# A change to a kernel

A Trainium2 kernel in raw Bass for eight cores. Each change is traced through the code before it is run; then its result is given, and at the end why.

## The inputs

From the reference program:

~~~python
D_MODEL = 1024
BATCH = 8
SEQ = 4096
DEPTH = 1
EPS = 1e-6
D_FF = 2816
CONV_CH = D_MODEL
CONV_WIDTH = 31
HEAD_DIM = 64
N_Q_HEADS = 16
N_KV_HEADS = 4
GROUP = N_Q_HEADS // N_KV_HEADS
WINDOW = 128
BLOCK = WINDOW
N_BUCKETS = 32
MAX_DISTANCE = 128
Q_W = N_Q_HEADS * HEAD_DIM
KV_W = N_KV_HEADS * HEAD_DIM
SPLITS = (2 * CONV_CH, Q_W, KV_W, KV_W, D_MODEL, D_MODEL)
IN_W = sum(SPLITS)
kernel_name = "hybrid_conformer_conv_swa_sink_macaron"
def setup_inputs(seed: int = 0) -> dict:
    key = jax.random.key(seed)
    ks = jax.random.split(key, 24)
    f32 = jnp.float32
    def w(k, shape, fan_in):
        return jax.random.normal(k, shape, f32) * (fan_in ** -0.5)
    def gain(k, n):
        return jnp.ones((n,), f32) + 0.01 * jax.random.normal(k, (n,), f32)
    return {
        "x": jax.random.normal(ks[0], (BATCH, SEQ, D_MODEL), f32),
        "ffn1_norm": gain(ks[1], D_MODEL),
        "ffn1_w_in": w(ks[2], (D_MODEL, 2 * D_FF), D_MODEL),
        "ffn1_w_out": w(ks[3], (D_FF, D_MODEL), D_FF),
        "mix_norm": gain(ks[4], D_MODEL),
        "w_in": w(ks[5], (D_MODEL, IN_W), D_MODEL),
        "conv_dw_kernel": w(ks[6], (CONV_WIDTH, CONV_CH), CONV_WIDTH),
        "conv_dw_bias": 0.01 * jax.random.normal(ks[7], (CONV_CH,), f32),
        "conv_ln_g": gain(ks[8], CONV_CH),
        "conv_ln_b": 0.01 * jax.random.normal(ks[9], (CONV_CH,), f32),
        "conv_w_proj": w(ks[10], (CONV_CH, D_MODEL), CONV_CH),
        "q_norm": gain(ks[11], HEAD_DIM),
        "k_norm": gain(ks[12], HEAD_DIM),
        "attn_sinks": jax.random.normal(ks[13], (N_Q_HEADS,), f32),
        "rel_bias": 0.1 * jax.random.normal(ks[14], (N_BUCKETS, N_Q_HEADS), f32),
        "attn_w_o": w(ks[15], (Q_W, D_MODEL), Q_W),
        "w_out": w(ks[16], (D_MODEL, D_MODEL), D_MODEL),
        "ffn2_norm": gain(ks[17], D_MODEL),
        "ffn2_w_in": w(ks[18], (D_MODEL, 2 * D_FF), D_MODEL),
        "ffn2_w_out": w(ks[19], (D_FF, D_MODEL), D_FF),
    }
~~~

## The kernel

This version passes the check below. Parts that the changes do not touch are left out, as marked.

~~~python
import math
from contextlib import ExitStack
import numpy as np
import concourse.bass as bass
import concourse.mybir as mybir
from concourse.bass_utils import run_bass_kernel_spmd
F32 = mybir.dt.float32
BF16 = mybir.dt.bfloat16
AF = mybir.ActivationFunctionType
ALU = mybir.AluOpType
S = 4096
D = 1024
DFF = 2816
FC = DFF // 128
KC = D // 128
EPS = 1e-6
CW = 31
T = 512
NT = S // T
QS = [(0, 6), (6, 12), (12, 17), (17, 22)]
NSLOT = 11
KB = 1024
FIRST = """p00 p01 t00 p02 t01 p03 t02 p10 t03 u00 p11 p12 u01 p13 t10 t11 t12 t13 u10 u11 u02 p20 u12 p21 t20 u03 p22 u13 t21 p23 u04 t22 u14
           t23 u20 p30 u05 t30 u21 p31 p32 u15 t31 u22 t32 p33 u23 u24 t33 u25 u30 u31 u32 u33 u34 u35"""
def ffn_steps(k):
    steps = []
    pend = None
    for s in range(2):
        for q, (f0, f1) in enumerate(QS):
            if k == 0 and s == 0 and q == 0:
                for w in FIRST.split():
                    i, n = int(w[1]), int(w[2])
                    steps.append(({"p": "pre", "t": "turn", "u": "up"}[w[0]], 0, 0, i, n))
                steps += [("down", 0, 0, i, 0) for i in range(4)]
                continue
            for i in range(4):
                steps += [("up", s, q, i, f) for f in range(f0, f1)]
                if pend is not None:
                    steps.append(pend)
                pend = ("down", s, q, i, 0)
    steps.append(pend)
    return steps
def norms_after(s, q, i):
    jobs = []
    if q == 3:
        jobs.append(("fin", s, i))
        if s == 0 and i > 0:
            jobs.append(("mk", 1, i - 1))
    if (s, q, i) == (1, 0, 0):
        jobs.append(("mk", 1, 3))
    return jobs
def conv_steps():
    def mix(one, other):
        out = []
        for n in range(max(len(one), len(other))):
            out += one[n:n + 1] + other[n:n + 1]
        return out
    def four(what, s, c):
        return [(what, s, c, i) for i in range(4)]
    seq = four("glu", 0, 0) + four("gate", 0, 0)
    for c in range(1, 8):
        seq += four("glu", 0, c) + mix(four("gate", 0, c), four("conv", 0, c - 1))
    seq += mix(four("glu", 1, 0), four("conv", 0, 7))
    seq += mix(four("gate", 1, 0), [("ln", 0, 0, 2), ("ln", 0, 2, 4)])
    seq += mix(four("glu", 1, 1), [("ln", 0, 4, 5), ("ln", 0, 5, 6)])
    seq += mix(four("gate", 1, 1), [("ln", 0, 6, 8), ("ln", 0, 8, 10)])
    seq += mix(four("glu", 1, 2), [("ln", 0, 10, 11), ("ln", 0, 11, 12)])
    seq += mix(four("gate", 1, 2), [("ln", 0, 12, 14), ("ln", 0, 14, 16)])
    convs = [("conv", 1, c, G) for c in range(8) for G in range(4)]
    ahead = [1, 1, 1, 2, 1, 2, 1, 2, 1, 2, 1, 2, 1, 1, 2, 1, 1, 2, 1, 1]
    for n in range(20):
        seq.append(("glu", 1, 3 + n // 4, n % 4))
        for _ in range(ahead[n]):
            seq.append(convs.pop(0))
    seq += mix(four("gate", 1, 3), convs)
    for k in range(4):
        seq += mix(four("gate", 1, 4 + k), [("ln", 1, 4 * k, 4 * k + 2), ("ln", 1, 4 * k + 2, 4 * k + 4)])
    return seq
def att_steps():
    fill = [
# ... lines 81 to 88 left out
    ]
    steps = [("q", 0, 8), ("q", 0, 0), ("b", 0, 8), ("q", 0, 1), ("b", 0, 0), ("v", 0, 0), ("v", 0, 1), ("b", 0, 1), ("q", 0, 2),
             ("q", 0, 3), ("b", 0, 2), ("q", 0, 9), ("b", 0, 3), ("q", 0, 4), ("b", 0, 9), ("q", 0, 5), ("b", 0, 4), ("q", 0, 6),
             ("b", 0, 5), ("q", 0, 7), ("b", 0, 6), ("v", 0, 2), ("b", 0, 7), ("v", 0, 3)]
    last = None
    for t in range(NT):
        for k in range(8):
            steps.append(("sc", t, k))
            for part in range(2):
                for w in fill[k][part].split():
                    if w[0] in "qbv" and t + 1 < NT:
                        steps.append((w[0], t + 1, int(w[1:])))
                    back = t - 2 if w[0] == "o" and k == 0 else t - 1
                    if w[0] in "mo" and back >= 0:
                        steps.append((w[0], back, 2 * int(w[1]) + int(w[2])))
                if part == 0 and last is not None:
                    steps.append(("av",) + last)
            last = (t, k)
    steps.append(("av",) + last)
    steps += [("o", NT - 2, x) for x in range(4, 8)]
    tail_m = [("m", NT - 1, x) for x in range(16)]
    tail_o = [("o", NT - 1, x) for x in range(8)]
    return steps, tail_m, tail_o
def build():
    nc = bass.Bass("TRN2", target_bir_lowering=False, dynamic_dma_scratch_size=8192)
    es = ExitStack()
    def din(name, shape, dtype=F32):
        return nc.dram_tensor(name, shape, dtype, kind="ExternalInput").ap()
    def scr(name, shape, dtype):
        return nc.dram_tensor(name, shape, dtype).ap()
    x_d = din("x", [S, D])
    wu_d = [din("w1u", [FC, 128, 2048])]
    wd_d = [din("w1d", [FC, 128, D])]
    wu_d.append(din("w2u", [FC, 128, 2048]))
    wd_d.append(din("w2d", [FC, 128, D]))
    wb_d = din("wb", [16, 128, 2048])
    wq_d = din("wq", [6, 128, 2048])
# ... lines 126 to 139 left out
    out_d = nc.dram_tensor("out", [S, D], F32, kind="ExternalOutput").ap()
# ... lines 141 to 148 left out
    def buf(name, kb, shape, dtype):
        off = base + int(kb * KB)
        n = int(np.prod(shape)) * (4 if dtype == F32 else 2)
        assert off % 64 == 0 and off + n <= nc.sbuf_usable_end, (name, off + n)
        return nc.alloc_sbuf_tensor_at(name, [128] + list(shape), dtype, offset=off)
    gA = buf("gA", 0, [D], F32)
    gB = buf("gB", 4, [D], F32)
    xb = [buf("x%d" % i, 8 + 4 * i, [D], F32) for i in range(16)]
    hA = [buf("hA%d" % i, 72 + 8 * i, [KC, T], BF16) for i in range(4)]
    hid = [buf("hid%d" % i, [104, 110, 198][i], [6, T], BF16) for i in range(3)]
# ... lines 159 to 161 left out
    ident = buf("ident", 170, [128], BF16)
    xnA = [buf("xnA%d" % i, 182 + 2 * i, [D], BF16) for i in range(4)]
    xnH = [buf("xnH%d" % i, 206 + 2 * i, [D], BF16) for i in range(4)]
    tfA = [[buf("tfA%d_%d" % (k, i), o, [T], F32) for i, o in enumerate(offs)]
           for k, offs in enumerate(([190, 192, 194, 196], [194, 196, 204, 206]))]
    junkA = buf("junkA", 204, [D], BF16)
    hs = [hA, [hA[3], hA[1], hA[0], hA[2]]]
    hidr = [hid, [hid[2], hid[1], hid[0]]]
# ... lines 170 to 183 left out
    EB = [buf("EB%d" % i, 194 + 6 * i, [3, T], F32) for i in range(2)]
# ... lines 185 to 189 left out
    wQ = [buf("wQ%d" % i, [116, 120, 124, 128, 144, 148][i], [KC, 256], BF16) for i in range(6)]
    sq = [buf("sq%d" % i, 160 + i, [T], BF16) for i in range(3)]
    rs = [buf("rs%d" % i, 163 + 2 * i, [T], F32) for i in range(3)]
    et = [buf("et%d" % i, 169 + 3 * i, [3, T], BF16) for i in range(2)]
# ... lines 194 to 215 left out
    ps = es.enter_context(nc.psum_tensor("ps", [128, 8, 512], F32))
    def sem(name):
        return es.enter_context(nc.semaphore("s_" + name))
    def sems(name, n):
        return [sem("%s%d" % (name, i)) for i in range(n)]
    tp_done, upa_done, upb_done, dn_done = sem("tp"), sem("upa"), sem("upb"), sem("dn")
    glug_done, glua_done, gate_done, conv_done = sem("glug"), sem("glua"), sem("gate"), sem("conv")
# ... lines 223 to 225 left out
    expd, qsq, rln, rsq, dln, den = [sem(n) for n in ("expd", "qsq", "rln", "rsq", "dln", "den")]
    hdve, mul, res, rsd, xnd = sem("hdve"), sem("mul"), sem("res"), sem("rsd"), sem("xnd")
    glud, cevd, std, agd, rvd, n1d, lnd, cst = [sem(n) for n in ("glud", "cevd", "std", "agd", "rvd", "n1d", "lnd", "cst")]
    qnd, vbd, mrg, dadd, od, ores = [sem(n) for n in ("qnd", "vbd", "mrg", "dadd", "od", "ores")]
    toepd, ptd, mgd, pcst, epd, vpd = [sem(n) for n in ("toepd", "ptd", "mgd", "pcst", "epd", "vpd")]
    x_dma, wu_dma, wd_dma = sems("x", 16), sems("wu", NSLOT), sems("wd", NSLOT)
    xo_dma, xt_dma = sems("xo", 4), sems("xt", 4)
    hB_dma, wG_dma, wS_dma, kk_dma = sems("hB", 5), sems("wG", 4), sems("wS", 3), sems("kk", 2)
    zo_dma, zi_dma, sig_dma, so_dma = sems("zo", 2), sems("zi", 4), sems("sig", 6), sems("so", 7)
    hM_dma, wQ_dma, wM_dma, wO_dma = sems("hM", 2), sem("wQ"), sem("wM"), sem("wO")
    cact_dma, sg_dma, xM_dma, xo3_dma = sems("cact", 2), sems("sgl", 6), sems("xM", 5), sems("xo3", 2)
    eb_dma = sem("eb")
    cast_dma, gain_dma, const_dma, ln_dma = [sem(n) for n in ("cast", "gain", "const", "ln")]
    F = [ffn_steps(0), ffn_steps(1)]
    UP, DN = {}, {}
    for k in range(2):
        for what, s, q, i, f in F[k]:
            if what == "up":
                UP[k, s, i, f] = len(UP) + 1
            elif what == "down":
                DN[k, s, q, i] = 8 * (len(DN) + 1)
    HIDPREV = {}
    for k in range(2):
        order = [(s, q, i) for s in range(2) for q in range(4) for i in range(4)]
        ring = [-1 if k == 0 and u == 0 else (u - 1 if k == 0 and u < 4 else (u - 4 if k == 0 else u) % 3) for u in range(32)]
        for u, key in enumerate(order):
            old = [v for v in range(u) if ring[v] == ring[u]]
            HIDPREV[(k,) + key] = (ring[u], DN[(k,) + order[old[-1]]] if old else 0)
    NRM = {}
    for i in range(4):
        for tb in range(4):
            NRM["st", 0, i, tb] = len(NRM) + 1
    for what, s, q, i, f in F[0]:
        if what == "down":
            for tag, s1, i1 in norms_after(s, q, i):
                for tb in range(4):
                    NRM[tag, s1, i1, tb] = len(NRM) + 1
    CONV = conv_steps()
    ACTN, TFFREE, SIG = {}, [], {}
    last_of = [None] * 6
    for what, s, c, i in CONV:
        for j in range({"glu": 1, "gate": 2}.get(what, 0)):
            n = len(TFFREE)
            TFFREE.append(last_of[n % 6])
            g = (8 * s + c) * 4 + i
            if what == "glu":
                ACTN["glu", g] = n
                last_of[n % 6] = (glud, g + 1)
            else:
                ACTN["gate", 2 * g + j] = n
                SIG[n % 6] = SIG.get(n % 6, 0) + 16
                SIG["tile", 4 * s + i, 2 * c + j] = (n % 6, SIG[n % 6])
                last_of[n % 6] = (sig_dma[n % 6], SIG[n % 6])
    ATT, TAIL_M, TAIL_O = att_steps()
    MIX = ATT + F[1][:2] + TAIL_M + F[1][2:4] + TAIL_O + F[1][4:]
    RUN = {"sc": 0.5, "av": 1.0, "q": 1.75, "b": 0.3, "v": 0.9, "m": 1.75, "o": 1.75}
    STAY = {"sc": 2.8, "av": 4.5, "q": 7.0, "b": 1.2, "v": 1.5, "m": 1.5, "o": 1.5}
    NUM, BK, cnt, now, until = {}, {}, {}, 0.0, [0.0] * 8
    for st in MIX:
        if st[0] in ("up", "down"):
            continue
        cnt[st[0]] = cnt.get(st[0], 0) + 1
        NUM[st] = cnt[st[0]]
        if st[0] in "mo" and st[1] == NT - 1:
            BK[st] = [4 + (cnt["m"] + cnt.get("o", 0)) % 4]
            continue
        BK[st] = sorted(range(8), key=lambda b: until[b])[:{"sc": 4, "av": 2}.get(st[0], 1)]
        now = max([now] + [until[b] for b in BK[st]]) + RUN[st[0]]
# ... lines 294 to 297 left out
    for t in range(NT):
        for tb in range(4):
            NRM["op", t, tb] = len(NRM) + 1
    XM, used = {}, [0] * 5
    for t in range(NT):
        for tb in range(4):
# ... lines 304 to 306 left out
    def wait_all(e, some, value):
        for s_ in some:
            e.wait_ge(s_, value)
    def conv_out(e):
        for sl in range(7):
            e.wait_ge(so_dma[sl], 16 * ((6 if sl == 0 else 5 if sl < 3 else 0) + (3 if sl < 2 else 2)))
    def tensor(e):
        held = {}
        def room(b):
            if b in held:
                e.wait_ge(*held[b])
        def mm8(out, lhs, rhs, n=KC):
            for j in range(n):
                inst = e.matmul(out, lhs(j), rhs(j), start=j == 0, stop=j == n - 1)
            return inst
        def turn(i, tb):
            m = 4 * i + tb
            for q in range(2):
                b = 4 + 2 * q + tb % 2
                room(b)
                e.wait_ge(xnd, m + 1)
                for k in range(4):
                    inst = e.matmul(ps[:, b, 128 * k:128 * k + 128], xnA[m % 4][:, 512 * q + 128 * k:512 * q + 128 * k + 128], ident[:],
                                    start=True, stop=True)
                inst.then_inc(tp_done, 1)
                held[b] = ((hact, hdve)[q], m + 1)
        def ffn(k, steps):
            for what, s, q, i, f in steps:
                f0, f1 = QS[q]
                if what == "turn":
                    turn(i, f)
                elif what == "up":
                    n, sl, h = UP[k, s, i, f], slots[k][f % NSLOT], hs[k][i]
                    if f == 0 and k == 1:
                        e.wait_ge(xt_dma[i], 64 + 16 * (s + 1))
                    elif f == 0 and s == 0:
                        e.wait_ge(hact, 4 * i + 4)
                        e.wait_ge(hdve, 4 * i + 4)
                    elif f == 0:
                        wait_all(e, xt_dma, 16 * (i + 1))
                    if i == 0:
                        e.wait_ge(wu_dma[sl], 16 * (4 * k + 2 * s + f // NSLOT + 1))
                    for b, c0, done, free in (((n - 1) % 2, 0, upa_done, silu), (2 + (n - 1) % 2, 128, upb_done, mul)):
                        room(b)
                        mm8(ps[:, b, :], lambda kc: wup[sl][:, kc, c0:c0 + 128], lambda kc: h[:, kc, :]).then_inc(done, 1)
                        held[b] = (free, n)
                elif what == "down":
                    r = HIDPREV[k, s, q, i][0]
                    hd = hidX if r < 0 else hidr[k][r]
                    e.wait_ge(mul, UP[k, s, i, f1 - 1])
                    if i == 0:
                        for f in range(f0, f1):
                            e.wait_ge(wd_dma[slots[k][f % NSLOT]], 16 * (4 * k + 2 * s + f // NSLOT + 1))
                    for tb in range(4):
                        for hf in range(2):
                            n = DN[k, s, q, i] - 7 + 2 * tb + hf
                            b = 4 + (n - 1) % 4
                            room(b)
                            mm8(ps[:, b, :], lambda j: hd[:, j, 128 * tb:128 * tb + 128],
                                lambda j: wdn[slots[k][(f0 + j) % NSLOT]][:, 512 * hf:512 * hf + 512], f1 - f0).then_inc(dn_done, 1)
                            held[b] = (res, n)
        e.wait_ge(cast_dma, 16)
        ffn(0, F[0])
        for what, s, c, i in CONV:
# ... lines 371 to 410 left out
        for st in MIX:
            what, t, u = st[:3]
            if what in ("up", "down"):
                ffn(1, [st])
                continue
            n, bk = NUM[st], BK[st]
            for b in bk:
# ... lines 418 to 426 left out
            elif what == "b":
                e.wait_ge(qsq, n)
                e.matmul(ps[:, bk[0], :], bones[:], sq[(n - 1) % 3][:], start=True, stop=True).then_inc(b_done, 1)
                held[bk[0]] = (rln, n)
            elif what == "v":
# ... lines 432 to 454 left out
            elif what == "av":
# ... lines 456 to 460 left out
                def lhs(w, i, k, rr):
                    return ones[rr, :] if w else vb[rr, k, 64 * (2 * p + i):64 * (2 * p + i) + 64]
                for w in range(2):
                    for hf in range(lo, 2):
                        for i in range(2):
                            e.matmul(ps[64 * i:64 * i + 64, bk[hf], 256 * w:256 * w + 256], lhs(w, i, keys[hf], slice(None)),
                                     p_[:, i, 256 * hf:256 * hf + 256], start=w == 0, stop=w == 1 and hf not in rows)
                for w in range(2):
                    for i in range(2):
# ... lines 470 to 495 left out
    def scalar(e):
        def square(x, junk, n):
            if n > 16:
                e.wait_ge(xnd, n - 16)
            if n > 1:
                e.wait_ge(sqd, n - 1)
            e.activation(out=junk, in_=x, func=AF.Square, scale=1.0 / 32, accum_out=ssum[:, (n - 1) % 16:(n - 1) % 16 + 1]).then_inc(sqd, 1)
        def turn(i, tb):
            e.wait_ge(tp_done, 2 * (4 * i + tb) + 1)
            e.activation(out=hs[0][i][:, 0:4, 128 * tb:128 * tb + 128], in_=ps[:, 4 + tb % 2, :].rearrange("p (k t) -> p k t", k=4),
                         func=AF.Copy).then_inc(hact, 1)
        def ffn(k, steps):
            for what, s, q, i, f in steps:
                if what == "pre":
                    e.wait_ge(x_dma[4 * i + f], 16)
                    square(xb[4 * i + f][:], junkA[:], 4 * i + f + 1)
                elif what == "turn":
                    turn(i, f)
                elif what == "up":
                    n = UP[k, s, i, f]
                    e.wait_ge(upa_done, n)
                    if k == 1 and n == UP[1, 0, 0, 0]:
                        e.wait_ge(ptd, 3 * 64)
                    if n > 4:
                        e.wait_ge(mul, n - 4)
                    e.activation(out=tfA[k][(n - 1) % 4][:], in_=ps[:, (n - 1) % 2, :], func=AF.Silu).then_inc(silu, 1)
                elif what == "down" and k == 0:
                    for tag, s1, i1 in norms_after(s, q, i):
                        for tb in range(4):
                            b = 4 * i1 + tb
                            if tag == "fin":
                                e.wait_ge(res, DN[k, s, q, i] - 6 + 2 * tb)
                            else:
                                e.wait_ge(x_dma[b], 48)
                            square(xb[b][:], junkA[:], NRM[tag, s1, i1, tb])
        ffn(0, F[0])
        wait_all(e, xo_dma, 16 * 8)
        for what, s, c, i in CONV:
            g = 8 * s + c
            if what == "glu":
                n = ACTN["glu", 4 * g + i]
                e.wait_ge(glug_done, 4 * g + i + 1)
                if TFFREE[n]:
                    e.wait_ge(*TFFREE[n])
                e.activation(out=tfB[n % 6][:], in_=ps[:, n % 3, :], func=AF.Tanh, scale=0.5).then_inc(tanh, 1)
            elif what == "gate":
                for j in range(2):
                    n = ACTN["gate", 2 * (4 * g + i) + j]
                    e.wait_ge(gate_done, 2 * (4 * g + i) + j + 1)
                    if TFFREE[n]:
                        e.wait_ge(*TFFREE[n])
                    e.activation(out=tfB[n % 6][:], in_=ps[:, n % 3, :], func=AF.Tanh, scale=0.5).then_inc(tanh, 1)
                if (g, i) == (7, 3):
                    e.wait_ge(eb_dma, 32)
                    for j in range(2):
                        for k in range(3):
                            e.activation(out=EB[j][:, k, :], in_=EB[j][:, k, :], func=AF.Exp).then_inc(ebx, 1)
                    e.wait_ge(const_dma, 48)
                    e.activation(out=snk[:], in_=snk[:], func=AF.Exp).then_inc(ebx, 1)
            elif what == "ln":
# ... lines 556 to 563 left out
        for idx, st in enumerate(MIX):
# ... lines 565 to 572 left out
            elif late[0] == "o" and late[2] % 2:
# ... lines 574 to 576 left out
                if m > 1:
                    e.wait_ge(xo3_dma[m % 2], 16 * (m // 2))
                square(xM[XM[t, tb][0]][:], xnM[m % 2][:], NRM["op", t, tb])
            what, t, u = st[:3]
            if what in ("up", "down"):
                ffn(1, [st])
            elif what == "q":
                n = NUM[st]
                e.wait_ge(q_done, n)
                if n > 3:
                    e.wait_ge(b_done, n - 3)
                e.activation(out=sq[(n - 1) % 3][:], in_=ps[:, BK[st][0], :], func=AF.Square).then_inc(qsq, 1)
            elif what == "b":
                n = NUM[st]
# ... lines 591 to 601 left out
                e_ = et[(n - 1) % 2]
                e.wait_ge(sc_done, n)
                if n == 1:
                    conv_out(e)
                if n > 2:
                    e.wait_ge(ptd, 3 * (n - 2))
                for i in range(2):
                    e.activation(out=e_[:, i, 256 * lo:T], in_=ps[:, bk[i], 256 * lo:T], func=AF.Exp).then_inc(expd, 1)
                for i in range(2):
                    e.activation(out=e_[mp, 2, 256 * i:256 * i + 256], in_=ps[mp, bk[2 + i], 0:256], func=AF.Exp).then_inc(expd, 1)
    def vector(e):
        def normed(x, gain, out, n):
            e.wait_ge(rsd, n)
            c = slice((n - 1) % 16, (n - 1) % 16 + 1)
            e.scalar_tensor_tensor(out=out, in0=x, scalar=rstd[:, c], in1=gain, op0=ALU.mult, op1=ALU.mult).then_inc(xnd, 1)
        def turn(i, tb):
            e.wait_ge(tp_done, 2 * (4 * i + tb) + 2)
            e.tensor_copy(out=hs[0][i][:, 4:8, 128 * tb:128 * tb + 128],
                          in_=ps[:, 6 + tb % 2, :].rearrange("p (k t) -> p k t", k=4)).then_inc(hdve, 1)
        def ffn(k, steps):
            for what, s, q, i, f in steps:
                f0, f1 = QS[q]
                if what == "pre":
                    m = 4 * i + f
                    if m > 3:
                        e.wait_ge(tp_done, 2 * (m - 3))
                    normed(xb[m][:], gA[:], xnA[m % 4][:], m + 1)
                elif what == "turn":
                    turn(i, f)
                elif what == "up":
                    n = UP[k, s, i, f]
                    r, freed = HIDPREV[k, s, q, i]
                    hd = hidX if r < 0 else hidr[k][r]
                    e.wait_ge(upb_done, n)
                    e.wait_ge(silu, n)
                    if f == f0 and freed:
                        e.wait_ge(dn_done, freed)
                    e.tensor_tensor(out=hd[:, f - f0, :], in0=ps[:, 2 + (n - 1) % 2, :], in1=tfA[k][(n - 1) % 4][:], op=ALU.mult).then_inc(mul, 1)
                elif what == "down":
                    jobs = norms_after(s, q, i) if k == 0 else []
                    fin = jobs and jobs[0][0] == "fin"
                    def store_norm(tb):
                        n, m = NRM["fin", s, i, tb], 16 * s + 4 * i + tb
                        if m > 3:
                            e.wait_ge(xo_dma[m % 4], 16 * (m // 4))
                        if m == 0:
                            e.wait_ge(const_dma, 48)
                        normed(xb[4 * i + tb][:], gB[:], xnA[m % 4][:], n)
                    for tb in range(4):
                        xt = xb[4 * i + tb]
                        if q == 0:
                            e.wait_ge(x_dma[4 * i + tb], 16 + 32 * s + 64 * k)
                        for hf in range(2):
                            n = DN[k, s, q, i] - 7 + 2 * tb + hf
                            e.wait_ge(dn_done, n)
                            if q:
                                e.wait_ge(res, DN[k, s, q - 1, i] - 7 + 2 * tb + hf)
                            xv = xt[:, 512 * hf:512 * hf + 512]
                            e.scalar_tensor_tensor(out=xv, in0=ps[:, 4 + (n - 1) % 4, :], scalar=0.5, in1=xv, op0=ALU.mult, op1=ALU.add).then_inc(res, 1)
                        if fin and tb:
                            store_norm(tb - 1)
                    if fin:
                        e.wait_ge(res, DN[k, s, q, i])
                        store_norm(3)
                    for tag, s1, i1 in jobs:
                        if tag == "mk":
                            for tb in range(4):
                                m = 4 * i1 + tb
                                if m > 3:
                                    e.wait_ge(xt_dma[m % 4], 16 * (m // 4))
                                normed(xb[m][:], gA[:], xnH[m % 4][:], NRM["mk", s1, i1, tb])
        e.wait_ge(gain_dma, 16)
        ffn(0, F[0][:F[0].index(("up", 0, 1, 2, 6))])
        e.wait_ge(pcst, 3)
        e.memset(bones[0:64, 0:64], 1.0).then_inc(cst, 1)
        e.memset(bones[64:128, 64:128], 1.0).then_inc(cst, 1)
        e.wait_ge(const_dma, 48)
        e.tensor_scalar_mul(out=qkg[:, 1:2], in0=qkg[:, 1:2], scalar1=8.0).then_inc(cst, 1)
        ffn(0, F[0][F[0].index(("up", 0, 1, 2, 6)):])
        def stats(s, r, j):
            e.wait_ge(cevd, 32 * s + 16 + 16 * j)
            if j == 0 and s == 1:
                e.wait_ge(agd, r + 1)
            e.bn_stats(out=bst[r][:, 6 * j:6 * j + 6], in_=y[:, r, 512 * j:512 * j + 512]).then_inc(std, 1)
        n_ln = 0
        for what, s, c, i in CONV:
            g = 8 * s + c
            if what == "glu":
                zf, n = zfm[c % 2], ACTN["glu", 4 * g + i]
                if g > 1 and i == 0:
                    e.wait_ge(zo_dma[c % 2], 16 * (g // 2))
                e.wait_ge(tanh, n + 1)
# ... lines 694 to 696 left out
            elif what == "conv":
                n, ch = 4 * g + i, 128 * c + 32 * i
                if n == 0:
                    wait_all(e, x_dma, 64)
                    e.wait_ge(ln_dma, 48)
                    e.tensor_scalar_mul(out=cbias[:], in0=cbias[:], scalar1=2.0).then_inc(cst, 1)
# ... lines 703 to 732 left out
        for idx, st in enumerate(MIX):
# ... lines 734 to 750 left out
            late = MIX[idx - 6] if idx > 5 else ("",)
            if late[0] != "o" or late[1] == NT - 1:
                late = MIX[idx - 3] if idx > 2 and MIX[idx - 3][1] == NT - 1 else ("",)
            if late[0] == "o" and late[2] % 2:
                t, tb = late[1], late[2] // 2
                n = NRM["op", t, tb]
                if (t, tb) == (0, 0):
                    e.wait_ge(gain_dma, 32)
                normed(xM[XM[t, tb][0]][:], gC[:], xnM[(4 * t + tb) % 2][:], n)
            what, t, u = st[:3]
            if what in ("up", "down"):
                ffn(1, [st])
            elif what == "v":
# ... lines 764 to 783 left out
                if hf == 0:
                    e.wait_ge(xM_dma[kx], 16 * (2 * use + 1))
                xv = xM[kx][:, 512 * hf:512 * hf + 512]
                e.scalar_tensor_tensor(out=xv, in0=ps[:, BK[st][0], :], scalar=0.5, in1=xv, op0=ALU.mult, op1=ALU.add).then_inc(ores, 1)
    def gpsimd(e):
        def load_up(k, s, f):
            sl = slots[k][f % NSLOT]
            e.dma_start(out=wup[sl][:], in_=wu_d[k][f].rearrange("p (k n) -> p k n", n=256)).then_inc(wu_dma[sl], 16)
        def load_dn(k, s, f):
            sl = slots[k][f % NSLOT]
            e.dma_start(out=wdn[sl][:], in_=wd_d[k][f]).then_inc(wd_dma[sl], 16)
        def rsqrt(n):
            e.wait_ge(sqd, n)
            c = slice((n - 1) % 16, (n - 1) % 16 + 1)
            e.tensor_scalar(out=ssum[:, c], in0=ssum[:, c], scalar1=EPS, scalar2=None, op0=ALU.add).then_inc(epd, 1)
            e.wait_ge(epd, n)
            e.tensor_tensor(out=rstd[:, c], in0=ssum[:, c], in1=mh[:, 0:1], op=ALU.pow).then_inc(rsd, 1)
        def after(s, f):
            return (s, f + NSLOT) if f < NSLOT else (s + 1, f - NSLOT)
        def ffn(k, steps):
            for what, s, q, i, f in steps:
                f0, f1 = QS[q]
                if what == "up" and i == 3 and after(s, f)[0] < 2 and (s, q) != (0, 3):
                    e.wait_ge(upb_done, UP[k, s, i, f])
                    load_up(k, *after(s, f))
                elif what == "down":
                    if i == 3 and after(s, f0)[0] < 2 and (s, q) != (0, 3):
                        e.wait_ge(dn_done, DN[k, s, q, i])
                        for f in range(f0, f1):
                            if after(s, f)[0] < 2:
                                load_dn(k, *after(s, f))
                    for tag, s1, i1 in norms_after(s, q, i) if k == 0 else []:
                        for tb in range(4):
                            rsqrt(NRM[tag, s1, i1, tb])
                    if (s, q, i) == (1, 0, 0):
                        wait_all(e, xt_dma, 64 if k == 0 else 96)
                        for f in range(QS[3][0], QS[3][1]):
                            load_up(k, 1, f - NSLOT)
                            load_dn(k, 1, f - NSLOT)
        e.dma_start(out=ident[:], in_=eye_d).then_inc(cast_dma, 16)
        e.memset(mh[:], -0.5).then_inc(pcst, 1)
        e.wait_ge(pcst, 1)
        rsqrt(1)
        load_up(0, 0, 0)
        rsqrt(2)
        rsqrt(3)
        load_up(0, 0, 1)
        for n in range(4, 7):
            rsqrt(n)
        for f in range(2, 6):
            load_up(0, 0, f)
        for n in range(7, 17):
            rsqrt(n)
        for f in range(6):
            load_dn(0, 0, f)
        e.memset(ones[:], 1.0).then_inc(pcst, 1)
        e.memset(bones[:], 0.0).then_inc(pcst, 1)
        e.wait_ge(upb_done, UP[0, 0, 3, 5])
        for f in range(6, 10):
            load_up(0, 0, f)
            load_dn(0, 0, f)
        e.wait_ge(dn_done, DN[0, 0, 0, 0])
        load_up(0, 0, 10)
        load_dn(0, 0, 10)
        for f in range(11, 17):
            load_up(0, 0, f)
        e.dma_start(out=cmask[:], in_=cmask_d).then_inc(cast_dma, 16)
        e.wait_ge(dn_done, DN[0, 0, 0, 3])
        for f in range(11, 17):
            load_dn(0, 0, f)
        rest = F[0].index(("up", 0, 1, 0, 6))
        cut = F[0].index(("down", 1, 2, 3, 0)) + 1
        ffn(0, F[0][rest:cut])
        def load_pair(dst, src, done):
            e.dma_start(out=dst, in_=src.rearrange("p (k n) -> p k n", n=256)).then_inc(done, 16)
        e.wait_ge(dn_done, DN[0, 1, 2, 3])
        for k in range(2):
            load_pair(wG[k][:], wb_d[k], wG_dma[k])
            load_pair(wS[k][:], wb_d[8 + k], wS_dma[k])
        ffn(0, F[0][cut:])
        e.wait_ge(dn_done, DN[0, 1, 3, 3])
        e.dma_start(out=kk[0][:], in_=kk_d[0]).then_inc(kk_dma[0], 16)
        for b in zsh:
# ... lines 867 to 869 left out
        for what, s, c, i in CONV:
# ... lines 871 to 918 left out
        for idx, st in enumerate(MIX[:len(ATT) + 4 + 16 + 8 + 2]):
            late = MIX[idx - 1] if idx else ("",)
            if late[0] == "m" and late[2] % 2:
                t, fc = late[1], late[2] // 2
                X = 16 * t + 2 * fc
# ... lines 924 to 964 left out
    def sync(e):
        def row(dst, src, done):
            e.dma_start(out=dst, in_=src.partition_broadcast(128)).then_inc(done, 16)
        def load_x(src, s, i):
            for tb in range(4):
                r0, b = (4 * s + i) * T + tb * 128, 4 * i + tb
                e.dma_start(out=xb[b][:], in_=src[r0:r0 + 128, :]).then_inc(x_dma[b], 16)
                if src is x_d and (s, i, tb) == (0, 0, 0):
                    row(gA[:], g1_d, gain_dma)
        def load_turned(dst, src, t, done):
            e.dma_start_transpose(out=dst, in_=src[t * T:(t + 1) * T, :]).then_inc(done, 16)
# ... lines 976 to 982 left out
        row(gB[:], g2_d, const_dma)
        e.dma_start(out=qkg[:], in_=qkg_d).then_inc(const_dma, 16)
        e.dma_start(out=snk[:], in_=snk_d).then_inc(const_dma, 16)
        def hB_ready(t):
            wait_all(e, xo_dma, 16 * (t + 1))
        for what, s, q, i, f in F[0]:
            if what != "down":
                continue
            for tag, s1, i1 in norms_after(s, q, i):
                if tag == "fin":
                    for tb in range(4):
                        r0, b = (4 * s + i) * T + tb * 128, 4 * i + tb
                        e.wait_ge(res, DN[0, s, q, i] - 6 + 2 * tb)
                        e.dma_start(out=x1_d[r0:r0 + 128, :], in_=xb[b][:]).then_inc(x_dma[b], 16)
                        if tb:
                            e.wait_ge(xnd, NRM["fin", s, i, tb - 1])
                            m = 16 * s + 4 * i + tb - 1
                            e.dma_start(out=xn2_d[r0 - 128:r0, :], in_=xnA[m % 4][:]).then_inc(xo_dma[m % 4], 16)
                    e.wait_ge(xnd, NRM["fin", s, i, 3])
                    m = 16 * s + 4 * i + 3
                    e.dma_start(out=xn2_d[r0:r0 + 128, :], in_=xnA[m % 4][:]).then_inc(xo_dma[m % 4], 16)
                    if s == 0:
                        for tb in range(4):
                            e.wait_ge(x_dma[4 * i + tb], 32)
                            r0 = (4 + i) * T + tb * 128
                            e.dma_start(out=xb[4 * i + tb][:], in_=x_d[r0:r0 + 128, :]).then_inc(x_dma[4 * i + tb], 16)
                    elif i == 0:
                        hB_ready(1)
# ... lines 1011 to 1016 left out
                else:
                    for tb in range(4):
                        m = 4 * i1 + tb
                        e.wait_ge(xnd, NRM["mk", 1, i1, tb])
                        if tb == 0:
                            e.wait_ge(upb_done, UP[0, 0, i1, 21])
                        e.dma_start_transpose(out=hs[0][i1][:, :, 128 * tb:128 * tb + 128], in_=xnH[m % 4][:]).then_inc(xt_dma[m % 4], 16)
            if (s, q, i) == (1, 2, 0):
                wait_all(e, xt_dma, 64)
                hB_ready(0)
                load_turned(hB[0][:], xn2_d, 0, hB_dma[0])
        e.wait_ge(dn_done, DN[0, 1, 3, 3])
        row(cbias[:], cb_d, ln_dma)
        row(lnb[:], lnb_d, ln_dma)
# ... lines 1031 to 1034 left out
        todo = []
        def load_z():
            s, c = todo.pop()
            n = 8 * s + c
            zs, zr = zsh[c % 4], z_d[c].rearrange("(g c) r m -> (c r) g m", c=8)
            e.wait_ge(zo_dma[c % 2], 16 * (n // 2 + 1))
            if n > 3:
                e.wait_ge(conv_done, 4 * (n - 3))
            if s == 0:
                e.wait_ge(pcst, 7)
                e.dma_start(out=zs[:, :, 2:130], in_=zr[:, :, 0:128]).then_inc(zi_dma[c % 4], 16)
            else:
                e.dma_start(out=zs[:], in_=zr[:, :, 126:256]).then_inc(zi_dma[c % 4], 16)
        for what, s, c, i in CONV:
# ... lines 1049 to 1077 left out
        def cact_load(t):
            conv_out(e)
            load_turned(cacts[t == NT - 1][:], cact_d, t, cact_dma[t == NT - 1])
        def sg_load(X):
            t, u = X // 16, X % 16
            if X > 5:
                e.wait_ge(mgd, (X - 6) // 2 + 1)
            k_, stored = SIG["tile", t, u]
            e.wait_ge(sig_dma[k_], stored)
            e.dma_start(out=sg[X % 6][:], in_=sig_d[t, u]).then_inc(sg_dma[X % 6], 16)
        def x1_load(t, tb):
            kx, use = XM[t, tb]
            if use:
                e.wait_ge(xM_dma[kx], 32 * use)
            r0 = t * T + 128 * tb
            e.wait_ge(x_dma[(4 * t + tb) % 16], 32 if t < 4 else 64)
            e.dma_start(out=xM[kx][:], in_=x1_d[r0:r0 + 128, :]).then_inc(xM_dma[kx], 16)
        def x2_store(t, tb):
            kx, use = XM[t, tb]
            r0 = t * T + 128 * tb
            e.wait_ge(ores, 8 * t + 2 * tb + 2)
            e.dma_start(out=x2_d[r0:r0 + 128, :], in_=xM[kx][:]).then_inc(xM_dma[kx], 16)
        def xn3_store(t, tb):
            m = 4 * t + tb
            e.wait_ge(xnd, NRM["op", t, tb])
            e.dma_start(out=xn3_d[128 * m:128 * m + 128, :], in_=xnM[m % 2][:]).then_inc(xo3_dma[m % 2], 16)
        def projected(t):
            e.wait_ge(q_done, NUM["q", t, 7])
            e.wait_ge(v_done, NUM["v", t, 3])
        def h3_load(s, i):
            t = 4 * s + i
            wait_all(e, xo3_dma, 16 * 2 * (t + 1))
            load_turned(hs[1][i][:], xn3_d, t, xt_dma[i])
# ... lines 1111 to 1163 left out
        for tb in range(4):
# ... lines 1165 to 1175 left out
        for what, s, q, i, f in F[1]:
            if what != "down" or q != 3:
                continue
            for tb in range(4):
                r0, b = (4 * s + i) * T + tb * 128, 4 * i + tb
                if (s, i, tb) == (1, 3, 3):
                    for hf in range(2):
                        c = slice(512 * hf, 512 * hf + 512)
                        e.wait_ge(res, DN[1, s, q, i] - 1 + hf)
                        e.dma_start(out=out_d[r0:r0 + 128, c], in_=xb[b][:, c]).then_inc(x_dma[12 + hf], 16)
                    continue
                e.wait_ge(res, DN[1, s, q, i] - 6 + 2 * tb)
                e.dma_start(out=out_d[r0:r0 + 128, :], in_=xb[b][:]).then_inc(x_dma[b], 16)
            if s == 0:
                if i == 0:
# ... lines 1191 to 1193 left out
                for tb in range(4):
                    e.wait_ge(x_dma[4 * i + tb], 96)
                    r0 = (4 + i) * T + tb * 128
                    e.dma_start(out=xb[4 * i + tb][:], in_=x2_d[r0:r0 + 128, :]).then_inc(x_dma[4 * i + tb], 16)
        for b in range(16):
            e.wait_ge(x_dma[b], 144 if b in (12, 13) else 112 if b == 15 else 128)
    with es:
        with nc.Block() as block:
# ... lines 1202 to 1207 left out
def bucket_of(d):
    if d < 16:
        return d
    val = np.log(np.float32(d) / np.float32(16)) / np.float32(math.log(128 / 16)) * np.float32(16)
    return min(16 + int(np.float32(val)), 31)
def lay_out(inp):
    a = {k: np.asarray(v, dtype=np.float32) for k, v in inp.items() if k != "x"}
    def pairs(w1, w2):
        n = w1.shape[1] // 128
        r = lambda w: w.reshape(KC, 128, n, 128).transpose(2, 1, 0, 3)
        return np.ascontiguousarray(np.concatenate([r(w1), r(w2)], axis=3).reshape(n, 128, 2048))
# ... lines 1219 to 1257 left out
    return {
# ... lines 1259 to 1271 left out
        "qkg": np.ascontiguousarray(np.stack([np.tile(a["q_norm"], 2), np.tile(a["k_norm"], 2)], axis=1)),
# ... lines 1273 to 1275 left out
_NC_CACHE = {}
def kernel(**inputs):
    ncores = 8
    if "nc" not in _NC_CACHE:
        _NC_CACHE["nc"] = build()
    nc = _NC_CACHE["nc"]
    x = np.ascontiguousarray(np.asarray(inputs["x"], dtype=np.float32))
    shared = lay_out(inputs)
    in_maps = [dict(shared, x=x[b]) for b in range(ncores)]
    res = run_bass_kernel_spmd(nc, in_maps, core_ids=list(range(ncores)))
    return np.stack([np.asarray(r["out"], dtype=np.float32) for r in res.results], axis=0)
~~~

## The check

Each version is built for the chip and then run in the instruction-level simulator with its race detector on. The run must end, and the outputs must be finite and agree with the reference within bounds. A version can fail by a data race, a semaphore race, a deadlock, NaN or inf, wrong values, a read of memory that it has not written, or a refusal by the build. The simulator fills memory that was never written with NaN and refuses most reads of bytes that still belong to an earlier tile.

## Change 1, to the kernel above

~~~diff
--- before.py
+++ after.py
@@ -39,7 +39,26 @@
                     steps.append(pend)
                 pend = ("down", s, q, i, 0)
     steps.append(pend)
-    return steps
+    return steps if k else with_norms(steps)
+def with_norms(steps):
+    out, todo, made = [], [], []
+    def spread(n):
+        for _ in range(n):
+            if todo:
+                out.append(("sq",) + todo[0])
+            if len(made) > 1 or (made and not todo):
+                out.append(("nm",) + made.pop(0))
+            if todo:
+                made.append(todo.pop(0))
+    for st in steps:
+        out.append(st)
+        if st[0] == "up":
+            spread(2)
+        elif st[0] == "down":
+            todo += [(tag, s, i, tb) for tag, s, i in norms_after(*st[1:4]) for tb in range(4)]
+    while todo or made:
+        spread(1)
+    return out
 def norms_after(s, q, i):
     jobs = []
     if q == 3:
@@ -256,10 +275,8 @@
         for tb in range(4):
             NRM["st", 0, i, tb] = len(NRM) + 1
     for what, s, q, i, f in F[0]:
-        if what == "down":
-            for tag, s1, i1 in norms_after(s, q, i):
-                for tb in range(4):
-                    NRM[tag, s1, i1, tb] = len(NRM) + 1
+        if what == "sq":
+            NRM[s, q, i, f] = len(NRM) + 1
     CONV = conv_steps()
     ACTN, TFFREE, SIG = {}, [], {}
     last_of = [None] * 6
@@ -332,7 +349,7 @@
                 held[b] = ((hact, hdve)[q], m + 1)
         def ffn(k, steps):
             for what, s, q, i, f in steps:
-                f0, f1 = QS[q]
+                f0, f1 = QS[q] if what in ("up", "down") else (0, 0)
                 if what == "turn":
                     turn(i, f)
                 elif what == "up":
@@ -519,15 +536,13 @@
                     if n > 4:
                         e.wait_ge(mul, n - 4)
                     e.activation(out=tfA[k][(n - 1) % 4][:], in_=ps[:, (n - 1) % 2, :], func=AF.Silu).then_inc(silu, 1)
-                elif what == "down" and k == 0:
-                    for tag, s1, i1 in norms_after(s, q, i):
-                        for tb in range(4):
-                            b = 4 * i1 + tb
-                            if tag == "fin":
-                                e.wait_ge(res, DN[k, s, q, i] - 6 + 2 * tb)
-                            else:
-                                e.wait_ge(x_dma[b], 48)
-                            square(xb[b][:], junkA[:], NRM[tag, s1, i1, tb])
+                elif what == "sq":
+                    tag, s1, i1, tb = s, q, i, f
+                    if tag == "fin":
+                        e.wait_ge(res, DN[k, s1, 3, i1] - 6 + 2 * tb)
+                    else:
+                        e.wait_ge(x_dma[4 * i1 + tb], 48)
+                    square(xb[4 * i1 + tb][:], junkA[:], NRM[tag, s1, i1, tb])
         ffn(0, F[0])
         wait_all(e, xo_dma, 16 * 8)
         for what, s, c, i in CONV:
@@ -620,7 +635,7 @@
                           in_=ps[:, 6 + tb % 2, :].rearrange("p (k t) -> p k t", k=4)).then_inc(hdve, 1)
         def ffn(k, steps):
             for what, s, q, i, f in steps:
-                f0, f1 = QS[q]
+                f0, f1 = QS[q] if what in ("up", "down") else (0, 0)
                 if what == "pre":
                     m = 4 * i + f
                     if m > 3:
@@ -638,15 +653,6 @@
                         e.wait_ge(dn_done, freed)
                     e.tensor_tensor(out=hd[:, f - f0, :], in0=ps[:, 2 + (n - 1) % 2, :], in1=tfA[k][(n - 1) % 4][:], op=ALU.mult).then_inc(mul, 1)
                 elif what == "down":
-                    jobs = norms_after(s, q, i) if k == 0 else []
-                    fin = jobs and jobs[0][0] == "fin"
-                    def store_norm(tb):
-                        n, m = NRM["fin", s, i, tb], 16 * s + 4 * i + tb
-                        if m > 3:
-                            e.wait_ge(xo_dma[m % 4], 16 * (m // 4))
-                        if m == 0:
-                            e.wait_ge(const_dma, 48)
-                        normed(xb[4 * i + tb][:], gB[:], xnA[m % 4][:], n)
                     for tb in range(4):
                         xt = xb[4 * i + tb]
                         if q == 0:
@@ -658,18 +664,21 @@
                                 e.wait_ge(res, DN[k, s, q - 1, i] - 7 + 2 * tb + hf)
                             xv = xt[:, 512 * hf:512 * hf + 512]
                             e.scalar_tensor_tensor(out=xv, in0=ps[:, 4 + (n - 1) % 4, :], scalar=0.5, in1=xv, op0=ALU.mult, op1=ALU.add).then_inc(res, 1)
-                        if fin and tb:
-                            store_norm(tb - 1)
-                    if fin:
-                        e.wait_ge(res, DN[k, s, q, i])
-                        store_norm(3)
-                    for tag, s1, i1 in jobs:
-                        if tag == "mk":
-                            for tb in range(4):
-                                m = 4 * i1 + tb
-                                if m > 3:
-                                    e.wait_ge(xt_dma[m % 4], 16 * (m // 4))
-                                normed(xb[m][:], gA[:], xnH[m % 4][:], NRM["mk", s1, i1, tb])
+                elif what == "nm" and s == "fin":
+                    tag, s1, i1, tb = s, q, i, f
+                    m = 16 * s1 + 4 * i1 + tb
+                    if m > 3:
+                        e.wait_ge(xo_dma[m % 4], 16 * (m // 4))
+                    if m == 0:
+                        e.wait_ge(const_dma, 48)
+                    e.wait_ge(res, DN[k, s1, 3, i1] - 6 + 2 * tb)
+                    normed(xb[4 * i1 + tb][:], gB[:], xnA[m % 4][:], NRM[tag, s1, i1, tb])
+                elif what == "nm":
+                    tag, s1, i1, tb = s, q, i, f
+                    m = 4 * i1 + tb
+                    if m > 3:
+                        e.wait_ge(xt_dma[m % 4], 16 * (m // 4))
+                    normed(xb[m][:], gA[:], xnH[m % 4][:], NRM[tag, s1, i1, tb])
         e.wait_ge(gain_dma, 16)
         ffn(0, F[0][:F[0].index(("up", 0, 1, 2, 6))])
         e.wait_ge(pcst, 3)
@@ -802,7 +811,10 @@
             return (s, f + NSLOT) if f < NSLOT else (s + 1, f - NSLOT)
         def ffn(k, steps):
             for what, s, q, i, f in steps:
-                f0, f1 = QS[q]
+                if what == "sq":
+                    rsqrt(NRM[s, q, i, f])
+                    continue
+                f0, f1 = QS[q] if what == "down" else (0, 0)
                 if what == "up" and i == 3 and after(s, f)[0] < 2 and (s, q) != (0, 3):
                     e.wait_ge(upb_done, UP[k, s, i, f])
                     load_up(k, *after(s, f))
@@ -812,10 +824,7 @@
                         for f in range(f0, f1):
                             if after(s, f)[0] < 2:
                                 load_dn(k, *after(s, f))
-                    for tag, s1, i1 in norms_after(s, q, i) if k == 0 else []:
-                        for tb in range(4):
-                            rsqrt(NRM[tag, s1, i1, tb])
-                    if (s, q, i) == (1, 0, 0):
+                    if (s, q, i) == (1, 0, 1):
                         wait_all(e, xt_dma, 64 if k == 0 else 96)
                         for f in range(QS[3][0], QS[3][1]):
                             load_up(k, 1, f - NSLOT)
~~~

### Trace

1. The hunks, in order.
- `ffn_steps`: for k = 0 the list goes through the new `with_norms`, which puts `("sq", tag, s, i, tb)` and `("nm", tag, s, i, tb)` among the steps. F[1] is unchanged.
- `NRM`: numbers now come from the `sq` entries.
- `tensor.ffn`: `f0, f1` are (0, 0) for other steps.
- `scalar.ffn`: squares move from `down` to `sq` (xb, junkA, ssum, `sqd`).
- `vector.ffn`: `f0, f1` guarded; `store_norm` and the `mk` loop move from `down` to `nm` (xb, xnA, xnH, rstd, `xnd`).
- `gpsimd.ffn`: `rsqrt` moves to `sq`; the late weight load moves from (1,0,0) to (1,0,1).

2. Do all consumers unpack the new tuples? They have five fields, like the others. The `UP`/`DN` loop tests `up` and `down`; sync skips all but `down`. In tensor and vector, `QS[q]` is indexed only for `up` or `down`. In gpsimd `sq` continues, `nm` gets (0, 0) and meets no branch, and the `up` branch uses `f`, not `f0`. `MIX` takes only F[1], which `return steps if k else ...` leaves plain. The `.index(...)` calls name steps that still exist. Closed.

3. `spread` by hand with four jobs. Trip 1: sq0, made=[0]. Trip 2: sq1, no nm since `len(made)` is 1 and todo is not empty; made=[0,1]. Trip 3: sq2, nm0. Trip 4: sq3, nm1; todo is empty. Trip 5: nm2. Trip 6: nm3. So J jobs need J+2 trips; eight need ten. Each `up` gives two trips.

4. Does the numbering hold? `todo` and `made` are both FIFO, so sq order and nm order are the same: fin before mk, tb inside. The 16 `st` norms keep 1..16, and ("fin",0,0,0) is 17. Vector's k-th `xnd` increment is therefore norm k, as are `sqd`, `epd` and `rsd`. The waits `xnd` ≥ NRM[...] on sync stay exact.

5. The groups, placed in the list.
- down(0,3,0) comes after ups (0,3,1): four jobs in ups (0,3,2), five ups, ten trips.
- down(0,3,1): fin(0,1) and mk(1,0), eight jobs in ups (0,3,3), five ups, ten trips, exactly enough.
- down(0,3,2): fin(0,2), mk(1,1), in ups (1,0,0), twelve trips.
- down(0,3,3): fin(0,3), mk(1,2), in ups (1,0,1), twelve trips.
- down(1,0,0): mk(1,3), in ups (1,0,2), twelve trips, six needed.
- down(1,3,2) and down(1,3,3) stand together at the end: eight jobs, drained by `while todo or made`.

6. Can PE's `wait_all(e, xt_dma, 16 * (i + 1))` at up(1,0,i,0) wait for an nm that vector reaches only after that up? mk(1,0) ends before down(0,3,2), ahead of up(1,0,0,0). mk(1,1) ends within ups (1,0,0), mk(1,2) within ups (1,0,1), mk(1,3) within ups (1,0,2). Each is ahead of the up that needs it. No cycle here, though mk(1,0) has no trip to spare.

7. Does gpsimd's `wait_all(e, xt_dma, 64 ...)` deadlock at its new place? down(1,0,1) stands after ups (1,0,2), so all four `sq` of mk(1,3) precede it and gpsimd has done those `rsqrt`s. Vector's nm and sync's transposes need nothing later from gpsimd. The weights it loads are f = 6..10 of s = 1, first needed at up(1,1,0,6), which stands after ups (1,0,3), later in the list. At the old place the wait would now precede the `sq` steps; the shift avoids that.

8. Are those weight slots free? Slots of f = 17..21 were read by up(0,3,*) and down(0,3,*). The mk(1,3) transposes wait for `upb_done` of UP[0,0,3,21], and xt_dma 64 includes them. For wdn, `rsqrt` of fin(0,3) waited `sqd`, whose square waited `res` at DN[0,0,3,3], which follows `dn_done`. Slot 6 still sees loads in the order (0,6), (0,17), (1,6), (1,17), so `wu_dma` thresholds agree.

9. Sync against the delayed norms. For fin(0,1) sync waits `res`, stores x1, waits `xnd`, stores xn2, waits x_dma 32 and loads the next x; then mk(1,0). Vector's order is fin(0,1) then mk(1,0), the same. Scalar's mk(1,0) square waits `x_dma[b]` ≥ 48, loaded by sync after fin(0,0), a whole group earlier. For mk(1,3) that load follows fin(0,3), whose nm steps end in the preceding group. Vector's `xo_dma` at m = 4 wants 16, the store of m = 0, also earlier. Nothing waits forward.

10. Could xb be overwritten before a delayed norm reads it? For fin(0,i), the s = 1 load waits `xnd` of NRM["fin",0,i,3]; the x1 store is covered by x_dma 32, the square by `sqd`, `rsd`, `xnd`. For mk(1,i), the next writer is vector's down(1,0,i): mk(1,2)'s nm ends in ups (1,0,1) and down(1,0,2) comes after ups (1,0,3); mk(1,3) ends in ups (1,0,2) before down(1,0,3). Their squares are ordered ahead through `rsd`. Closed.

11. Waits of the removed vector block: `xo_dma`, `const_dma` at m = 0, and `xt_dma` are kept. The same-engine write of xb before normed matters, since the Trainium skill's VectorE page warns that the pipeline flush does not make a same-engine read-after-write safe. The new line `e.wait_ge(res, DN[k, s1, 3, i1] - 6 + 2 * tb)` names exactly the hf = 1 add of that tb, and in-order increments cover hf = 0. For mk, x arrives by DMA; scalar waited 48, and the order passes through `sqd` and `rsd`.

12. Rings. ssum and rstd have 16 columns and at most eight jobs are open; `square` still waits `xnd` n-16 and `sqd` n-1. That also orders junkA. xnH[m % 4] waits for the transpose of m-4; xnA likewise for its store. Each semaphore's next DMA is issued only after the `xnd` that followed the previous wait, so no increments mix. xnA's first reuse at m = 0 comes after all `turn` steps, whose `tp_done` waits vector passed.

13. Is there a cycle through PE's banks? Bank release by mul may now wait behind an nm, which waits `rsd`, then gpsimd's `sq`, then scalar's `sq`. gpsimd may first wait `upb_done` or `dn_done` of steps earlier in the list, and scalar waits `res` of an earlier down. Every edge points backwards in one common list.

14. The handover to CONV: gpsimd finishes its `rsqrt`s in F[0][cut:] before the kk load, scalar waits all `xo_dma`, and vector finishes its nm steps. This is the order the old block gave. Some overlapping buffers there are left out, but no wait in front of their writers was removed.

15. Weighing: no fault follows from the printed lines. The riskiest new access is vector's deferred mk read of xb and the transpose it feeds, closed by the list placement in steps 5 and 6 and by `wait_all(e, xt_dma, 16 * (i + 1))`. The arithmetic and operands are the same as before. The forecast is a pass.

Verdict before the run: it passes the check (chance of passing: 91 in 100).

### Result

The version passed the check.

## Why change 1 passed

A near version deadlocked:

~~~text
DeadlockException: Deadlock detected!
simulate(): machine quiescent with 5 timeline(s) still parked — deadlock:
  Core 0: PE waits for SP, SP waits for DVE, DVE waits for PE.
  Core 0: PE is stuck at I-2861 (EventSemaphore, just after kernel.py:337): s_xt1 (Sem195) is 0 and must be >= 16. SP I-28756 (DmaTransposeAnt, kernel.py:1032) would add 16, but comes 1 instruction after I-28755, where SP is stuck; 5 more instructions would add to it.
[cut]
~~~

From that version to this one:

~~~diff
--- before.py
+++ after.py
@@ -54,5 +54,5 @@
         out.append(st)
         if st[0] == "up":
-            spread(2 if len(todo) > 4 else 1)
+            spread(2)
         elif st[0] == "down":
             todo += [(tag, s, i, tb) for tag, s, i in norms_after(*st[1:4]) for tb in range(4)]
@@ -825,5 +825,5 @@
                             if after(s, f)[0] < 2:
                                 load_dn(k, *after(s, f))
-                    if (s, q, i) == (1, 0, 0):
+                    if (s, q, i) == (1, 0, 1):
                         wait_all(e, xt_dma, 64 if k == 0 else 96)
                         for f in range(QS[3][0], QS[3][1]):
~~~

The tightest place is PE's first up of s = 1: `wait_all(e, xt_dma, 16 * (i + 1))` needs the transposes of ("mk", 1, 0), and vector must reach all four of those `nm` steps before the first `up` of s = 1 in its own list. Those norms come from down(0,3,1) together with the four `fin` jobs, and have only the five ups (0,3,3). `spread(2)` gives ten trips; eight jobs need ten, so the last `nm` just fits.

The near version had `spread(2 if len(todo) > 4 else 1)`. With eight jobs the trips per up are 2, 2, 1, 1, 1, seven in all, and the last emits the fifth norm, tb = 0 of mk(1,0). Tb = 1 falls behind up(1,0,0,0) in vector's list. This fits the message: `s_xt1` is 0 where 16 is needed, PE waits for SP, SP for DVE, DVE for PE. That SP sits on `xnd` and DVE on `upb_done` is likely; the message prints neither.

The rule comes from the code: each engine walks its list in order, so a norm must stand ahead of the up that waits for it.

The other differing line, `(1, 0, 1)`, keeps gpsimd's `xt_dma` 64 wait behind its own `rsqrt`s for mk(1,3). By the code the old place would block as well; that alone was not run.

On a chip. No chip run of this version is shown, and a pass in the simulator leaves that open.

The trace in hindsight. The forecast was right. Step 5 decided it: "five ups, ten trips, exactly enough" for eight jobs, and step 6 tied that to the wait on `xt_dma`, noting that mk(1,0) has no trip to spare. Recounted, ten trips are needed and five ups at two trips give ten. Step 7 also found the reason for moving the weight load to (1, 0, 1). 

Step 14 rested partly on left-out lines for the overlapping buffers, and step 8 on the unprinted `slots`. The pass settles both for the simulated run only.

To carry over. When per-tile work is spread over later steps of a list that all engines walk in order, count how many items each gap can emit against how many it must, pipeline lag included, and check that each item lands before the step whose wait needs it on another engine.
